# A change to a kernel

A Trainium2 kernel in Tile. Each change is traced through the code before it is run; then its result is given, and at the end why.

## The inputs

From the reference program:

~~~python
D_MODEL = 1024
BATCH = 1
SEQ = 1024
DEPTH = 1
CHUNK = 64
D_MIX = D_MODEL
RET_WIDTH = D_MIX // 2
RET_HEADS = 4
RET_DK = RET_WIDTH // RET_HEADS
RET_DV = RET_WIDTH // RET_HEADS
ROPE_BASE = 10000.0
GLA_WIDTH = D_MIX - RET_WIDTH
GLA_HEADS = 4
GLA_KEY_WIDTH = GLA_WIDTH // 2
GLA_DK = GLA_KEY_WIDTH // GLA_HEADS
GLA_DV = GLA_WIDTH // GLA_HEADS
GLA_GATE_RANK = 16
GLA_GATE_TAU = 16.0
D_FF = 4 * D_MODEL
LN_EPS = 1e-5
DEEPNORM_ALPHA = (2.0 * DEPTH) ** 0.25
DEEPNORM_BETA = (8.0 * DEPTH) ** -0.25
IN_SPLITS = (RET_WIDTH, RET_WIDTH, RET_WIDTH, RET_WIDTH,
             GLA_KEY_WIDTH, GLA_KEY_WIDTH, GLA_WIDTH, GLA_WIDTH, GLA_GATE_RANK)
D_IN_PROJ = sum(IN_SPLITS)
VALUE_SLOTS = (2, 6)
kernel_name = 'hybrid_retention_gla_deepnorm_adaln'
_first_inputs = setup_inputs
_narrow_inputs = setup_inputs
~~~

The reference program's inputs, by name, type and shape:

~~~text
x: float32 [1, 1024, 1024]
c: float32 [1, 1024]
w_ada: float32 [1, 1024, 6144]
b_ada: float32 [1, 6144]
w_in: float32 [1, 1024, 3600]
ret_norm_w: float32 [1, 512]
gla_gate_w: float32 [1, 16, 256]
gla_gate_b: float32 [1, 256]
gla_norm_w: float32 [1, 512]
w_out: float32 [1, 1024, 1024]
ln1_w: float32 [1, 1024]
ln1_b: float32 [1, 1024]
w_ff1: float32 [1, 1024, 4096]
w_ff2: float32 [1, 4096, 1024]
ln2_w: float32 [1, 1024]
ln2_b: float32 [1, 1024]
~~~

## The kernel

This version passes the check below.

~~~python
from contextlib import ExitStack
import numpy as np
import concourse.bass as bass
import concourse.tile as tile
from concourse import mybir
from concourse._compat import with_exitstack
F32 = mybir.dt.float32
F32R = mybir.dt.float32r
I32 = mybir.dt.int32
U32 = mybir.dt.uint32
AF = mybir.ActivationFunctionType
ALU = mybir.AluOpType
P = 128
D = 1024
SEQ = 1024
NT = SEQ // P
NK = D // P
HALF = 512
CHUNK = 64
EPS = 1e-5
ALPHA = 2.0 ** 0.25
D_FF = 4096
NSLOT = 86
NST = 6
C_ID = 0
C_TRI = 128
C_DEC = 256
C_QD = C_DEC + 512
C_M64 = C_QD + 512
C_LV = C_M64 + 128
LEVELS = (32, 16, 8, 4, 2, 1)
C_KD = C_LV + 128 * len(LEVELS)
C_N = C_KD + 4
O_RQ, O_RK, O_RV, O_RG, O_GQ, O_GK, O_GV, O_GG, O_GL = 0, 512, 1024, 1536, 2048, 2304, 2560, 3072, 3584
def shape_constants():
    half = 64
    inv = (1.0 / (np.float32(10000.0) ** np.linspace(0.0, 1.0, half, dtype=np.float32))).astype(np.float32)
    ang = np.arange(SEQ, dtype=np.float32)[None, :] * inv[:, None]
    cos = np.cos(ang.astype(np.float64)).astype(np.float32)
    sin = np.sin(ang.astype(np.float64)).astype(np.float32)
    cosT = np.concatenate([cos, cos], 0)
    sinT = np.concatenate([sin, -sin], 0)
    lg = np.log1p(-(2.0 ** (-5.0 - np.arange(4, dtype=np.float64))))
    i = np.arange(P)
    s, t = i[:, None], i[None, :]
    c = np.zeros((P, C_N), np.float32)
    c[:, C_ID:C_ID + P] = np.eye(P)
    c[:, C_TRI:C_TRI + P] = ((s <= t) & (s // CHUNK == t // CHUNK)) / 16.0
    for h in range(4):
        dec = np.exp(lg[h] * np.abs(s - t)) * (s // CHUNK <= t // CHUNK) * 128.0 ** -0.5
        c[:, C_DEC + P * h:C_DEC + P * (h + 1)] = dec
        c[:, C_QD + P * h:C_QD + P * (h + 1)] = (np.exp(lg[h] * (i + 1.0)) * 128.0 ** -0.5)[None, :]
        c[:, C_KD + h] = np.exp(lg[h] * (P - 1.0 - i))
    c[:, C_M64:C_M64 + P] = (s < 64) & (t >= 64)
    for n, h in enumerate(LEVELS):
        c[:, C_LV + P * n:C_LV + P * (n + 1)] = (s // (2 * h) == t // (2 * h)) & (s // h != t // h)
    gam = [float(np.exp(lg[h] * P)) for h in range(4)]
    return np.ascontiguousarray(cosT), np.ascontiguousarray(sinT), c, gam
@with_exitstack
def layer_kernel(ctx: ExitStack, tc, x, c, w_ada, b_ada, w_in, ret_norm_w, gla_gate_w, gla_gate_b,
                 gla_norm_w, w_out, ln1_w, ln1_b, w_ff1, w_ff2, ln2_w, ln2_b, cosT, sinT, cst, out, gam):
    nc = tc.nc
    V, A, G, T = nc.vector, nc.scalar, nc.gpsimd, nc.tensor
    cp = ctx.enter_context(tc.tile_pool(name="cp", bufs=1))
    sp = ctx.enter_context(tc.tile_pool(name="sp", bufs=NSLOT))
    st = ctx.enter_context(tc.tile_pool(name="st", bufs=NST))
    sm = ctx.enter_context(tc.tile_pool(name="sm", bufs=4))
    pj = ctx.enter_context(tc.tile_pool(name="pj", bufs=4, space=bass.MemoryType.PSUM))
    mx = ctx.enter_context(tc.tile_pool(name="mx", bufs=4, space=bass.MemoryType.PSUM))
    uid = [0]
    def nm(s):
        uid[0] += 1
        return f"{s}_{uid[0]}"
    def S(shape=(P, HALF), dt=F32, n="s"):
        return sp.tile(list(shape), dt, tag="S", name=nm(n))
    def stage(shape=(P, HALF)):
        return st.tile(list(shape), F32, tag="st", name=nm("st"))
    def pjt(shape=(P, HALF)):
        return pj.tile(list(shape), F32, tag="pj", name=nm("pj"))
    def mxt(shape=(P, HALF)):
        return mx.tile(list(shape), F32, tag="mx", name=nm("mx"))
    def small(n, tag, w=None, bufs=4, dt=F32):
        return sm.tile([P, n], dt, tag=tag, name=nm(tag), bufs=bufs)
    cst_sb = cp.tile([P, C_N], F32, tag="cst", name="cst_sb")
    nc.sync.dma_start(out=cst_sb[:, :C_DEC], in_=cst[:, :C_DEC])
    ident = cst_sb[:, C_ID:C_ID + P]
    tri = cst_sb[:, C_TRI:C_TRI + P]
    ones = cp.tile([P, P], F32, tag="ones", name="ones")
    V.memset(ones, 1.0)
    aux = cp.tile([64, P], F32, tag="aux", name="aux")
    nc.sync.dma_start(out=aux[0:48, :], in_=b_ada[0].rearrange("(r p) -> r p", p=P))
    nc.sync.dma_start(out=aux[48:56, :], in_=c[0].rearrange("(r p) -> r p", p=P))
    nc.sync.dma_start(out=aux[56:60, :], in_=ret_norm_w[0].rearrange("(r p) -> r p", p=P))
    nc.sync.dma_start(out=aux[60:64, :], in_=gla_norm_w[0].rearrange("(r p) -> r p", p=P))
    gw = cp.tile([17, 256], F32, tag="gw", name="gw")
    nc.sync.dma_start(out=gw[0:16, :], in_=gla_gate_w[0])
    nc.sync.dma_start(out=gw[16:17, :], in_=gla_gate_b)
    axp = mxt()
    T.transpose(out=axp[:, :64], in_=aux, identity=ident[:64, :64])
    colT = cp.tile([P, 64], F32, tag="colT", name="colT")
    V.tensor_copy(out=colT, in_=axp[:, :64])
    sc = cp.tile([P, 8], F32, tag="sc", name="sc")
    A.activation(sc, colT[:, 48:56], AF.Silu)
    mod = cp.tile([P, 32], F32, tag="mod", name="mod")
    def rsqrt(dst, var, n):
        v = small(n, f"rv{n}")
        y = small(n, f"ry{n}")
        t = small(n, f"rt{n}")
        V.tensor_scalar(out=v, in0=var, scalar1=EPS, scalar2=None, op0=ALU.add)
        V.tensor_scalar(out=y.bitcast(I32), in0=v.bitcast(I32), scalar1=-0.5, scalar2=float(0x5F3759DF),
                        op0=ALU.mult, op1=ALU.add)
        for i in range(3):
            V.scalar_tensor_tensor(out=t, in0=y, scalar=-0.5, in1=y, op0=ALU.mult, op1=ALU.mult)
            V.tensor_tensor(out=t, in0=t, in1=v, op=ALU.mult)
            V.scalar_tensor_tensor(out=dst if i == 2 else y, in0=t, scalar=1.5, in1=y, op0=ALU.add, op1=ALU.mult)
    def stats(parts, mv):
        bs = small(6 * len(parts), f"bs{len(parts)}")
        for i, a in enumerate(parts):
            V.bn_stats(out=bs[:, 6 * i:6 * i + 6], in_=a)
        V.bn_aggr(out=mv, in_=bs)
    def split(src, hi, lo, hi_eng=None, lo_eng=None):
        if hi_eng is V or hi_eng is G:
            hi_eng.tensor_copy(out=hi, in_=src)
        else:
            A.copy(out=hi, in_=src)
        (lo_eng or G).tensor_tensor(out=lo, in0=src, in1=hi.bitcast(F32), op=ALU.subtract)
    def mm3(ps, lh, ll, rh, rl, first, last):
        T.matmul(ps, lhsT=lh, rhs=rh, start=first, stop=False)
        T.matmul(ps, lhsT=lh, rhs=rl, start=False, stop=False)
        T.matmul(ps, lhsT=ll, rhs=rh, start=False, stop=last)
    wa = w_ada[0].rearrange("(k p) c -> k p c", p=P)
    def ada_load(cols, get):
        ws = []
        for k in range(NK):
            w = get()
            nc.sync.dma_start(out=w, in_=wa[k, :, cols:cols + HALF])
            ws.append(w)
        return ws
    def ada_sum(ws, ks):
        acc = S(n="ada")
        for n, k in enumerate(ks):
            if n == 0:
                V.tensor_scalar(out=acc, in0=ws[k], scalar1=sc[:, k:k + 1], scalar2=None, op0=ALU.mult)
            else:
                V.scalar_tensor_tensor(out=acc, in0=ws[k], scalar=sc[:, k:k + 1], in1=acc, op0=ALU.mult, op1=ALU.add)
        return acc
    def ada_cols(cols, dst, plus, get, npe=0):
        ws = ada_load(cols, get)
        acc = ada_sum(ws, range(npe, NK))
        ps = mxt()
        for j in range(4):
            o = slice(j * P, (j + 1) * P)
            T.matmul(ps[:, j:j + 1], lhsT=acc[:, o], rhs=ones[:, 0:1], start=True, stop=npe == 0)
            for k in range(npe):
                T.matmul(ps[:, j:j + 1], lhsT=ws[k][:, o], rhs=sc[:, k:k + 1], start=False, stop=k == npe - 1)
        b = cols // P
        V.scalar_tensor_tensor(out=dst, in0=ps[:, 0:4], scalar=plus, in1=colT[:, b:b + 4], op0=ALU.add, op1=ALU.add)
    def ada_row(cols, dst):
        acc = ada_sum(ada_load(cols, stage), range(NK))
        ps = mxt()
        T.matmul(ps, lhsT=ones, rhs=acc, start=True, stop=True)
        br = stage()
        nc.sync.dma_start(out=br, in_=b_ada[0:1, cols:cols + HALF].partition_broadcast(P))
        V.tensor_tensor(out=dst, in0=ps, in1=br, op=ALU.add)
    xT = [[None, None] for _ in range(NK)]
    def ln_x(h):
        xs, hs = [], []
        mv = small(8, "mvx", bufs=2)
        for j in range(4):
            t = 4 * h + j
            pr = []
            for q in range(2):
                a = S(n="x")
                nc.sync.dma_start(out=a, in_=x[0, t * P:(t + 1) * P, q * HALF:(q + 1) * HALF])
                pr.append(a)
            stats(pr, mv[:, 2 * j:2 * j + 2])
            xs.append(pr)
        mvv = mv.rearrange("p (j two) -> p j two", two=2)
        rs = small(4, "rsx", bufs=2)
        nb = small(4, "nbx", bufs=2)
        var = small(4, "varx", bufs=2)
        V.tensor_copy(out=var, in_=mvv[:, :, 1])
        rsqrt(rs, var, 4)
        V.scalar_tensor_tensor(out=nb, in0=mvv[:, :, 0], scalar=-1.0, in1=rs, op0=ALU.mult, op1=ALU.mult)
        for j in range(4):
            pr = []
            for q in range(2):
                a = S(n="xh")
                A.activation(a, xs[j][q], AF.Identity, bias=nb[:, j:j + 1], scale=rs[:, j:j + 1])
                pr.append(a)
            hs.append(pr)
        for k in range(NK):
            ps = pjt()
            for j in range(4):
                T.transpose(out=ps[:, j * P:(j + 1) * P], in_=hs[j][k // 4][:, (k % 4) * P:(k % 4 + 1) * P],
                            identity=ident)
            xT[k][h] = S(n="xT")
            A.copy(out=xT[k][h], in_=ps)
    uh = [[None, None] for _ in range(NK)]
    ul = [[None, None] for _ in range(NK)]
    def modulate(k, h, src, sh, s1):
        u = S(n="uf")
        V.tensor_scalar(out=u, in0=src, scalar1=s1, scalar2=sh, op0=ALU.mult, op1=ALU.add)
        uh[k][h] = S(dt=F32R, n="uh")
        ul[k][h] = S(dt=F32R, n="ul")
        split(u, uh[k][h], ul[k][h], lo_eng=V)
    ln_x(0)
    ada_cols(1024, mod[:, 8:12], 1.0, S, 4)
    ada_cols(0, mod[:, 0:4], 0.0, S, 4)
    for k in range(4):
        modulate(k, 0, xT[k][0], mod[:, k:k + 1], mod[:, 8 + k:9 + k])
    wi = w_in[0].rearrange("(k p) c -> p k c", p=P)
    def load_w(ranges, kk):
        n = sum(r[1] for r in ranges)
        hi, lo = [], []
        for k in range(0, NK, kk):
            w = stage((P, kk, n))
            o = 0
            for a, m in ranges:
                nc.sync.dma_start(out=w[:, :, o:o + m], in_=wi[:, k:k + kk, a:a + m])
                o += m
            th, tl = S((P, kk, n), F32R, "wh"), S((P, kk, n), F32R, "wl")
            split(w, th, tl)
            hi += [th[:, i, :] for i in range(kk)]
            lo += [tl[:, i, :] for i in range(kk)]
        return hi, lo
    W = {}
    order = []
    for kind in ("gqk0", "gqk1", "rqk0", "rqk1", "rqk2", "rqk3"):
        i = int(kind[3])
        for q, base in ((("gq", O_GQ), ("gk", O_GK)) if kind[0] == "g" else (("rq", O_RQ), ("rk", O_RK))):
            W[q, i] = [(base + P * i, P)], 4
    W["gv", 0] = [(O_GV, 256), (O_GL, 16)], 1
    W["gv", 1] = [(O_GV + 256, 256)], 2
    for i in range(2):
        W["rv", i] = [(O_RV + 256 * i, 256)], 2
        W["gg", i] = [(O_GG + 256 * i, 256)], 2
        W["rg", i] = [(O_RG + 256 * i, 256)], 2
    order = [("gv", 0), ("gq", 0), ("gk", 0), ("gq", 1), ("gk", 1), ("gv", 1), ("rv", 0), ("rq", 0), ("rk", 0),
             ("rq", 1), ("rk", 1), ("rv", 1), ("rq", 2), ("rk", 2), ("rq", 3), ("rk", 3),
             ("gg", 0), ("gg", 1), ("rg", 0), ("rg", 1)]
    loaded = {}
    def take(key, ahead=1):
        n = order.index(key)
        for u in order[:n + 1 + ahead]:
            if u not in loaded:
                loaded[u] = load_w(*W[u])
        return loaded[key]
    take(("gv", 0), 2)
    ln_x(1)
    ada_cols(1536, mod[:, 12:16], 1.0, S, 4)
    ada_cols(512, mod[:, 4:8], 0.0, S, 4)
    for h in range(2):
        for k in range(NK):
            if uh[k][h] is None:
                modulate(k, h, xT[k][h], mod[:, k:k + 1], mod[:, 8 + k:9 + k])
    nc.sync.dma_start(out=cst_sb[:, C_DEC:], in_=cst[:, C_DEC:])
    def token_major(w, t, ps):
        h, o = t // 4, (t % 4) * P
        for k in range(NK):
            mm3(ps, uh[k][h][:, o:o + P], ul[k][h][:, o:o + P], w[0][k], w[1][k], k == 0, k == NK - 1)
    def feature_major(key):
        w = take(key, 2)
        ps = [pjt(), pjt()]
        for k in range(NK):
            for h in range(2):
                mm3(ps[h], w[0][k], w[1][k], uh[k][h], ul[k][h], k == 0, k == NK - 1)
        return ps
    def values(key):
        w = take(key)
        res = []
        for tp in range(4):
            ps = pjt((P, 2, 256))
            for j in range(2):
                token_major(w, 2 * tp + j, ps[:, j, :])
            v = S((P, 2, 256), n="v")
            A.copy(out=v, in_=ps)
            res.append(v)
        return res
    def values_and_gate():
        w = take(("gv", 0))
        res, lr = [], []
        for tp in range(4):
            v = S((P, 2, 256), n="v")
            for j in range(2):
                ps = pjt((P, 272))
                token_major(w, 2 * tp + j, ps)
                A.copy(out=v[:, j, :], in_=ps[:, :256])
                g = small(16, "glr", bufs=8)
                V.tensor_copy(out=g, in_=ps[:, 256:])
                lr.append(g)
            res.append(v)
        return res, lr
    la = [None] * 4
    def gate_logits(lr):
        for h in range(2):
            ps = mxt()
            for j in range(4):
                T.transpose(out=ps[:16, j * P:(j + 1) * P], in_=lr[4 * h + j], identity=ident)
            gT = sm.tile([32, HALF], F32, tag="gT", name=nm("gT"), bufs=1)
            V.memset(gT, 1.0)
            V.tensor_copy(out=gT[:16], in_=ps[:16])
            for tp in range(2):
                zp = mxt((P, 2, 256))
                for j in range(2):
                    o = (2 * tp + j) * P
                    T.matmul(zp[:, j, :], lhsT=gT[:17, o:o + P], rhs=gw, start=True, stop=True)
                e = S((P, 2, 256), n="e")
                A.activation(e, zp, AF.Abs)
                A.activation(e, e, AF.Exp, scale=-1.0)
                A.activation(e, e, AF.Ln, bias=1.0)
                l = S((P, 2, 256), n="la")
                V.scalar_tensor_tensor(out=l, in0=zp, scalar=0.0, in1=e, op0=ALU.min, op1=ALU.subtract)
                la[2 * h + tp] = l
    gq = [[None, None], [None, None]]
    gk = [[None, None], [None, None]]
    def gla_qk(blk):
        for key, dst, s in (("gq", gq, 0.125), ("gk", gk, 1.0)):
            ps = feature_major((key, blk))
            for h in range(2):
                dst[blk][h] = S(n="gqk")
                A.activation(dst[blk][h], ps[h], AF.Copy, scale=s)
    gstate = [None, None]
    on = [[None, None] for _ in range(NK)]
    def gla(blk, h, gv):
        q, k = gq[blk][h], gk[blk][h]
        bp = mxt()
        for j in range(4):
            T.matmul(bp[:, j * P:(j + 1) * P], lhsT=la[2 * h + j // 2][:, j % 2, blk * P:(blk + 1) * P], rhs=tri,
                     start=True, stop=True)
        b, eb = S(n="b"), S(n="eb")
        A.copy(out=b, in_=bp)
        A.activation(eb, bp, AF.Exp)
        b3 = b.rearrange("p (n u) -> p n u", u=CHUNK)
        eb3 = eb.rearrange("p (n u) -> p n u", u=CHUNK)
        ek = S(n="ek")
        G.tensor_tensor(out=ek.rearrange("p (n u) -> p n u", u=CHUNK),
                        in0=b3[:, :, CHUNK - 1:CHUNK].broadcast_to([P, 8, CHUNK]), in1=b3, op=ALU.subtract)
        A.activation(ek, ek, AF.Exp)
        qB, kB = S(n="qB"), S(n="kB")
        V.tensor_tensor(out=qB, in0=q, in1=eb, op=ALU.mult)
        V.tensor_tensor(out=kB, in0=k, in1=ek, op=ALU.mult)
        am = [S(n="am"), S(n="am")]
        def scores(ka, qa, put):
            for hd in range(2):
                r = slice(64 * hd, 64 * hd + 64)
                ps = mxt()
                for j in range(4):
                    o = slice(j * P, (j + 1) * P)
                    T.matmul(ps[:, o], lhsT=ka[r, o], rhs=qa[r, o], start=True, stop=True)
                put(am[hd].rearrange("p (j t) -> p j t", t=P), ps.rearrange("p (j t) -> p j t", t=P))
        def cmask(o):
            return cst_sb[:, o:o + P].unsqueeze(1).broadcast_to([P, 4, P])
        def overlay(o):
            return lambda a, ps: V.copy_predicated(out=a, mask=cmask(o).bitcast(U32), data=ps)
        scores(kB, qB, lambda a, ps: V.tensor_tensor(out=a, in0=ps, in1=cmask(C_M64), op=ALU.mult))
        scores(k, q, overlay(C_ID))
        for n, u in enumerate(LEVELS):
            e = S(n="E")
            bv = b.rearrange("p (n u) -> p n u", u=2 * u)
            ev = e.rearrange("p (n u) -> p n u", u=2 * u)
            nb = HALF // (2 * u)
            ref = bv[:, :, u - 1:u].broadcast_to([P, nb, u])
            G.tensor_tensor(out=ev[:, :, :u], in0=ref, in1=bv[:, :, :u], op=ALU.subtract)
            G.tensor_tensor(out=ev[:, :, u:], in0=bv[:, :, u:], in1=ref, op=ALU.subtract)
            A.activation(e, e, AF.Exp)
            qe, ke = S(n="qe"), S(n="ke")
            V.tensor_tensor(out=qe, in0=q, in1=e, op=ALU.mult)
            V.tensor_tensor(out=ke, in0=k, in1=e, op=ALU.mult)
            scores(ke, qe, overlay(C_LV + P * n))
        eb4 = eb.rearrange("p (j c u) -> p j c u", c=2, u=CHUNK)
        qI, kI = S(n="qI"), S(n="kI")
        for src, dst, c0 in ((qB, qI, 0), (kB, kI, 1)):
            s4 = src.rearrange("p (j c u) -> p j c u", c=2, u=CHUNK)
            d4 = dst.rearrange("p (j c u) -> p j c u", c=2, u=CHUNK)
            G.tensor_copy(out=d4[:, :, c0, :], in_=s4[:, :, c0, :])
            G.tensor_tensor(out=d4[:, :, 1 - c0, :], in0=s4[:, :, 1 - c0, :],
                            in1=eb4[:, :, c0, CHUNK - 1:CHUNK].broadcast_to([P, 4, CHUNK]), op=ALU.mult)
        dt = small(4, "gdt", bufs=4)
        G.tensor_tensor(out=dt, in0=eb4[:, :, 0, CHUNK - 1], in1=eb4[:, :, 1, CHUNK - 1], op=ALU.mult)
        kp = mxt()
        for j in range(4):
            T.transpose(out=kp[:, j * P:(j + 1) * P], in_=kI[:, j * P:(j + 1) * P], identity=ident)
        kt = S(n="kt")
        A.copy(out=kt, in_=kp)
        op = [mxt((P, 4, P)), mxt((P, 4, P))]
        for j in range(4):
            t = 4 * h + j
            o = slice(j * P, (j + 1) * P)
            vt = gv[t // 2][:, t % 2, :]
            for hd in range(2):
                r = slice(64 * hd, 64 * hd + 64)
                if t > 0:
                    T.matmul(op[hd][:, j, :], lhsT=qI[r, o], rhs=gstate[blk][r, :], start=True, stop=False)
                T.matmul(op[hd][:, j, :], lhsT=am[hd][:, o], rhs=vt[:, hd * P:(hd + 1) * P], start=t == 0, stop=True)
            if t < NT - 1:
                up = mxt()
                for hd in range(2):
                    T.matmul(up[64 * hd:64 * hd + 64, :P], lhsT=kt[:, j * P + 64 * hd:j * P + 64 * hd + 64],
                             rhs=vt[:, hd * P:(hd + 1) * P], start=True, stop=True)
                ns = small(P, f"gs{blk}", bufs=2)
                if t == 0:
                    V.tensor_copy(out=ns, in_=up[:, :P])
                else:
                    V.scalar_tensor_tensor(out=ns, in0=gstate[blk], scalar=dt[:, j:j + 1], in1=up[:, :P],
                                           op0=ALU.mult, op1=ALU.add)
                gstate[blk] = ns
        for hd in range(2):
            sq = S((P, 4, P), n="sq")
            A.activation(sq, op[hd], AF.Square, scale=128.0 ** -0.5)
            ms, rs = small(4, "ms"), small(4, "grs")
            V.tensor_reduce(out=ms, in_=sq, axis=mybir.AxisListType.X, op=ALU.add)
            rsqrt(rs, ms, 4)
            g = S((P, 4, P), n="go")
            V.tensor_tensor(out=g, in0=op[hd], in1=rs.unsqueeze(2).broadcast_to([P, 4, P]), op=ALU.mult)
            on[4 + 2 * blk + hd][h] = g
    rstate = [None] * 4
    cs = []
    def load_rope():
        for src in (cosT, sinT):
            for h in range(2):
                a = S(n="rope")
                nc.sync.dma_start(out=a, in_=src[:, h * HALF:(h + 1) * HALF])
                cs.append(a)
    def retention_qk(hd):
        res = [[], []]
        for key in ("rq", "rk"):
            pss = feature_major((key, hd))
            for h, ps in enumerate(pss):
                t1, t2 = S(n="t1"), S(n="t2")
                V.tensor_tensor(out=t1, in0=ps, in1=cs[h], op=ALU.mult)
                V.tensor_tensor(out=t2[0:64], in0=ps[64:128], in1=cs[2 + h][64:128], op=ALU.mult)
                V.tensor_tensor(out=t2[64:128], in0=ps[0:64], in1=cs[2 + h][0:64], op=ALU.mult)
                G.tensor_tensor(out=t1, in0=t1, in1=t2, op=ALU.add)
                res[h].append(t1)
        return res
    def retention(hd, h, q, k, rv):
        qd = S(n="qd")
        G.tensor_tensor(out=qd.rearrange("p (j t) -> p j t", t=P), in0=q.rearrange("p (j t) -> p j t", t=P),
                        in1=cst_sb[:, C_QD + P * hd:C_QD + P * (hd + 1)].unsqueeze(1).broadcast_to([P, 4, P]),
                        op=ALU.mult)
        ps, kp = mxt((P, 4, P)), mxt()
        for j in range(4):
            o = slice(j * P, (j + 1) * P)
            T.matmul(ps[:, j, :], lhsT=k[:, o], rhs=q[:, o], start=True, stop=True)
            T.transpose(out=kp[:, o], in_=k[:, o], identity=ident)
        s = S((P, 4, P), n="rs")
        V.tensor_tensor(out=s, in0=ps,
                        in1=cst_sb[:, C_DEC + P * hd:C_DEC + P * (hd + 1)].unsqueeze(1).broadcast_to([P, 4, P]),
                        op=ALU.mult)
        kt = S(n="rkt")
        A.activation(kt, kp, AF.Copy, scale=cst_sb[:, C_KD + hd:C_KD + hd + 1])
        op = mxt((P, 4, P))
        mv = small(8, "rmv")
        for j in range(4):
            t = 4 * h + j
            o = slice(j * P, (j + 1) * P)
            ve = rv[t // 2][:, t % 2, (hd % 2) * P:(hd % 2 + 1) * P]
            if t > 0:
                T.matmul(op[:, j, :], lhsT=qd[:, o], rhs=rstate[hd], start=True, stop=False)
            T.matmul(op[:, j, :], lhsT=s[:, j, :], rhs=ve, start=t == 0, stop=True)
            if t < NT - 1:
                up = mxt()
                T.matmul(up[:, :P], lhsT=kt[:, o], rhs=ve, start=True, stop=True)
                ns = small(P, f"rst{hd}", bufs=2)
                if t == 0:
                    V.tensor_copy(out=ns, in_=up[:, :P])
                else:
                    V.scalar_tensor_tensor(out=ns, in0=rstate[hd], scalar=gam[hd], in1=up[:, :P],
                                           op0=ALU.mult, op1=ALU.add)
                rstate[hd] = ns
        for j in range(4):
            stats([op[:, j, :]], mv[:, 2 * j:2 * j + 2])
        mvv = mv.rearrange("p (j two) -> p j two", two=2)
        var, rs = small(4, "rvar"), small(4, "rrs")
        V.tensor_copy(out=var, in_=mvv[:, :, 1])
        rsqrt(rs, var, 4)
        r = S((P, 4, P), n="ro")
        for j in range(4):
            V.tensor_scalar(out=r[:, j, :], in0=op[:, j, :], scalar1=mv[:, 2 * j:2 * j + 1], scalar2=rs[:, j:j + 1],
                            op0=ALU.subtract, op1=ALU.mult)
        on[hd][h] = r
    mh = [[None, None] for _ in range(NK)]
    ml = [[None, None] for _ in range(NK)]
    def gates(kind, pr):
        w = take((("rg", "gg")[kind], pr))
        for h in range(2):
            ms = []
            for tp in range(2):
                ps = pjt((P, 2, 2, P))
                for j in range(2):
                    token_major(w, 4 * h + 2 * tp + j, ps[:, j, :, :].rearrange("p a b -> p (a b)"))
                g = S((P, 2, 2, P), n="sg")
                A.activation(g, ps, AF.Silu)
                m = S((P, 2, 2, P), n="mix")
                for i in range(2):
                    G.tensor_tensor(out=m[:, :, i, :], in0=g[:, :, i, :],
                                    in1=on[4 * kind + 2 * pr + i][h][:, 2 * tp:2 * tp + 2, :], op=ALU.mult)
                ms.append(m)
            for i in range(2):
                kb = 4 * kind + 2 * pr + i
                tp_ = mxt()
                for j in range(4):
                    T.transpose(out=tp_[:, j * P:(j + 1) * P], in_=ms[j // 2][:, j % 2, i, :], identity=ident)
                mh[kb][h], ml[kb][h] = S(dt=F32R, n="mh"), S(dt=F32R, n="ml")
                split(tp_, mh[kb][h], ml[kb][h], lo_eng=V)
    row = {}
    def rowt(name):
        row[name] = [S(n=name), S(n=name)]
        return row[name]
    gv0, lr = values_and_gate()
    gate_logits(lr)
    gla_qk(0)
    gla_qk(1)
    gla(0, 0, gv0)
    gv1 = values(("gv", 1))
    gla(0, 1, gv0)
    rv0 = values(("rv", 0))
    gla(1, 0, gv1)
    load_rope()
    r0 = retention_qk(0)
    gla(1, 1, gv1)
    r1 = retention_qk(1)
    retention(0, 0, *r0[0], rv0)
    retention(0, 1, *r0[1], rv0)
    rv1 = values(("rv", 1))
    retention(1, 0, *r1[0], rv0)
    retention(1, 1, *r1[1], rv0)
    r2 = retention_qk(2)
    g1 = rowt("g1")
    ada_row(2048, g1[0])
    retention(2, 0, *r2[0], rv1)
    retention(2, 1, *r2[1], rv1)
    ada_row(2560, g1[1])
    r3 = retention_qk(3)
    gates(1, 0)
    retention(3, 0, *r3[0], rv1)
    retention(3, 1, *r3[1], rv1)
    ada_cols(3072, mod[:, 16:20], 0.0, stage)
    gates(1, 1)
    ada_cols(3584, mod[:, 20:24], 0.0, stage)
    ada_cols(4096, mod[:, 24:28], 1.0, stage)
    gates(0, 0)
    ada_cols(4608, mod[:, 28:32], 1.0, stage)
    oh = [[None, None] for _ in range(NK)]
    ol = [[None, None] for _ in range(NK)]
    def load_out():
        for k in (4, 5, 6, 7, 0, 1, 2, 3):
            for q in range(2):
                w = stage()
                nc.sync.dma_start(out=w, in_=w_out[0, k * P:(k + 1) * P, q * HALF:(q + 1) * HALF])
                V.scalar_tensor_tensor(out=w, in0=w, scalar=colT[:, 56 + k:57 + k], in1=g1[q],
                                       op0=ALU.mult, op1=ALU.mult)
                oh[k][q], ol[k][q] = S(dt=F32R, n="oh"), S(dt=F32R, n="ol")
                split(w, oh[k][q], ol[k][q])
    def bcast_rows(name, src):
        r = rowt(name)
        for q in range(2):
            nc.sync.dma_start(out=r[q], in_=src[0:1, q * HALF:(q + 1) * HALF].partition_broadcast(P))
    gates(0, 1)
    load_out()
    bcast_rows("ln1_w", ln1_w)
    bcast_rows("ln1_b", ln1_b)
    acc = [[None, None] for _ in range(NT)]
    def normed(parts, dst_dt="xn"):
        mv, rs, nb = small(2, "mv"), small(1, "rs1"), small(1, "nb1")
        stats(parts, mv)
        rsqrt(rs, mv[:, 1:2], 1)
        V.scalar_tensor_tensor(out=nb, in0=mv[:, 0:1], scalar=-1.0, in1=rs, op0=ALU.mult, op1=ALU.mult)
        res = []
        for a in parts:
            r = S(n=dst_dt)
            A.activation(r, a, AF.Identity, bias=nb, scale=rs)
            res.append(r)
        return res
    def out_tile(t):
        h, o = t // 4, slice((t % 4) * P, (t % 4 + 1) * P)
        ys = []
        for q in range(2):
            xr = stage()
            nc.sync.dma_start(out=xr, in_=x[0, t * P:(t + 1) * P, q * HALF:(q + 1) * HALF])
            ps = pjt()
            for k in (4, 5, 6, 7, 0, 1, 2, 3):
                mm3(ps, mh[k][h][:, o], ml[k][h][:, o], oh[k][q], ol[k][q], k == 4, k == 3)
            y = S(n="y")
            V.scalar_tensor_tensor(out=y, in0=xr, scalar=ALPHA, in1=ps, op0=ALU.mult, op1=ALU.add)
            ys.append(y)
        xn = normed(ys)
        for q in range(2):
            G.tensor_tensor(out=xn[q], in0=xn[q], in1=row["ln1_w"][q], op=ALU.mult)
            a = S(n="acc")
            G.tensor_tensor(out=a, in0=xn[q], in1=row["ln1_b"][q], op=ALU.add)
            acc[t][q] = a
        return normed(acc[t], "x1n")
    def u2_half(h, xs):
        for k in range(NK):
            ps = mxt()
            for j in range(4):
                T.transpose(out=ps[:, j * P:(j + 1) * P], in_=xs[j][k // 4][:, (k % 4) * P:(k % 4 + 1) * P],
                            identity=ident)
            modulate(k, h, ps, mod[:, 16 + k:17 + k], mod[:, 24 + k:25 + k])
    xs = [out_tile(t) for t in range(4)]
    u2_half(0, xs)
    g2 = rowt("g2")
    ada_row(5120, g2[0])
    ada_row(5632, g2[1])
    xs = [out_tile(t) for t in range(4, 8)]
    u2_half(1, xs)
    NC = D_FF // 256
    w1v = w_ff1[0].rearrange("(kk k p) c -> kk p k c", p=P, k=2)
    FW1, FW2 = {}, {}
    def load_ff1(i):
        hi, lo = [], []
        for kk in range(4):
            w = stage((P, 2, 256))
            nc.sync.dma_start(out=w, in_=w1v[kk, :, :, 256 * i:256 * (i + 1)])
            th, tl = S((P, 2, 256), F32R, "wh"), S((P, 2, 256), F32R, "wl")
            split(w, th, tl)
            hi += [th[:, 0, :], th[:, 1, :]]
            lo += [tl[:, 0, :], tl[:, 1, :]]
        FW1[i] = hi, lo
    def load_ff2(i):
        hi, lo = [], []
        for fb in range(2):
            f = 2 * i + fb
            for q in range(2):
                w = stage()
                nc.sync.dma_start(out=w, in_=w_ff2[0, f * P:(f + 1) * P, q * HALF:(q + 1) * HALF])
                G.tensor_tensor(out=w, in0=w, in1=g2[q], op=ALU.mult)
                th, tl = S(dt=F32R, n="w2h"), S(dt=F32R, n="w2l")
                split(w, th, tl)
                hi.append(th)
                lo.append(tl)
        FW2[i] = hi, lo
    hh, hl = {}, {}
    def ff1(i, h):
        w = FW1[i]
        for fb in range(2):
            ps = pjt()
            o = slice(fb * P, (fb + 1) * P)
            for k in range(NK):
                mm3(ps, w[0][k][:, o], w[1][k][:, o], uh[k][h], ul[k][h], k == 0, k == NK - 1)
            r = S(n="r")
            A.activation(r, ps, AF.Relu)
            A.activation(r, r, AF.Square)
            a, b = S(dt=F32R, n="hh"), S(dt=F32R, n="hl")
            split(r, a, b, hi_eng=V, lo_eng=V)
            hh[i, fb, h], hl[i, fb, h] = a, b
    def ff2(i, t):
        h, o = t // 4, slice((t % 4) * P, (t % 4 + 1) * P)
        w = FW2[i]
        for q in range(2):
            ps = mxt()
            for fb in range(2):
                mm3(ps, hh[i, fb, h][:, o], hl[i, fb, h][:, o], w[0][2 * fb + q], w[1][2 * fb + q], fb == 0, fb == 1)
            if i == 0:
                V.scalar_tensor_tensor(out=acc[t][q], in0=acc[t][q], scalar=ALPHA, in1=ps, op0=ALU.mult, op1=ALU.add)
            else:
                V.tensor_tensor(out=acc[t][q], in0=acc[t][q], in1=ps, op=ALU.add)
    def final(t):
        xn = normed(acc[t])
        for q in range(2):
            G.tensor_tensor(out=xn[q], in0=xn[q], in1=row["ln2_w"][q], op=ALU.mult)
            V.tensor_tensor(out=xn[q], in0=xn[q], in1=row["ln2_b"][q], op=ALU.add)
            nc.sync.dma_start(out=out[0, t * P:(t + 1) * P, q * HALF:(q + 1) * HALF], in_=xn[q])
    load_ff1(0)
    load_ff2(0)
    load_ff1(1)
    ff1(0, 0)
    ff1(0, 1)
    bcast_rows("ln2_w", ln2_w)
    bcast_rows("ln2_b", ln2_b)
    for i in range(NC):
        if i + 1 < NC:
            load_ff2(i + 1)
            if i + 2 < NC:
                load_ff1(i + 2)
            ff1(i + 1, 0)
            ff1(i + 1, 1)
        for t in range(NT):
            ff2(i, t)
            if i == NC - 1:
                final(t)
_INS = ['x', 'c', 'w_ada', 'b_ada', 'w_in', 'ret_norm_w', 'gla_gate_w', 'gla_gate_b', 'gla_norm_w', 'w_out',
        'ln1_w', 'ln1_b', 'w_ff1', 'w_ff2', 'ln2_w', 'ln2_b']
def kernel(**inputs):
    import concourse.bacc as bacc
    from concourse.bass_utils import run_bass_kernel_spmd
    nc = bacc.Bacc("TRN2", target_bir_lowering=False, num_devices=1)
    cosT, sinT, cst, gam = shape_constants()
    arrays, args = {}, []
    named = [(n, np.ascontiguousarray(inputs[n])) for n in _INS]
    named += [("cosT", cosT), ("sinT", sinT), ("cst", cst)]
    for name, a in named:
        arrays[f"in_{name}"] = a
        args.append(nc.dram_tensor(f"in_{name}", a.shape, mybir.dt.from_np(a.dtype), kind="ExternalInput").ap())
    args.append(nc.dram_tensor("out_0", (1, SEQ, D), F32, kind="ExternalOutput").ap())
    with tile.TileContext(nc) as tc:
        layer_kernel(tc, *args, gam)
    r = run_bass_kernel_spmd(nc, [arrays], core_ids=[0])
    return r.results[0]["out_0"]
~~~

## The check

Each version is built for the chip and then run in the instruction-level simulator with its race detector on. The run must end, and the outputs must be finite and agree with the reference within bounds. A version can fail by a data race, a semaphore race, a deadlock, NaN or inf, wrong values, a read of memory that it has not written, or a refusal by the build. The simulator fills memory that was never written with NaN and refuses most reads of bytes that still belong to an earlier tile. Tile gives a tile its slot at its first write; tiles of one tag take their slots in the order in which the code first writes them, while other ready work may be reordered; a deadlock over slots is found when the kernel is built.

## Change 1, to the kernel above

~~~diff
--- before.py
+++ after.py
@@ -146,15 +146,17 @@
         return acc
     def ada_cols(cols, dst, plus, get, npe=0):
         ws = ada_load(cols, get)
-        acc = ada_sum(ws, range(npe, NK))
         ps = mxt()
-        for j in range(4):
-            o = slice(j * P, (j + 1) * P)
-            T.matmul(ps[:, j:j + 1], lhsT=acc[:, o], rhs=ones[:, 0:1], start=True, stop=npe == 0)
-            for k in range(npe):
-                T.matmul(ps[:, j:j + 1], lhsT=ws[k][:, o], rhs=sc[:, k:k + 1], start=False, stop=k == npe - 1)
+        for k in range(npe):
+            T.matmul(ps[0:1, :], lhsT=sc[:, k:k + 1], rhs=ws[k], start=k == 0, stop=False)
+        T.matmul(ps[0:1, :], lhsT=ones[:, 0:1], rhs=ada_sum(ws, range(npe, NK)), start=npe == 0, stop=True)
+        r = small(HALF, "arow", bufs=1)
+        A.copy(out=r[0:1, :], in_=ps[0:1, :])
+        pt = mxt()
+        for j in range(4):
+            T.matmul(pt[:, j:j + 1], lhsT=r[0:1, j * P:(j + 1) * P], rhs=ones[0:1, 0:1], start=True, stop=True)
         b = cols // P
-        V.scalar_tensor_tensor(out=dst, in0=ps[:, 0:4], scalar=plus, in1=colT[:, b:b + 4], op0=ALU.add, op1=ALU.add)
+        V.scalar_tensor_tensor(out=dst, in0=pt[:, 0:4], scalar=plus, in1=colT[:, b:b + 4], op0=ALU.add, op1=ALU.add)
     def ada_row(cols, dst):
         acc = ada_sum(ada_load(cols, stage), range(NK))
         ps = mxt()
@@ -204,11 +206,6 @@
         uh[k][h] = S(dt=F32R, n="uh")
         ul[k][h] = S(dt=F32R, n="ul")
         split(u, uh[k][h], ul[k][h], lo_eng=V)
-    ln_x(0)
-    ada_cols(1024, mod[:, 8:12], 1.0, S, 4)
-    ada_cols(0, mod[:, 0:4], 0.0, S, 4)
-    for k in range(4):
-        modulate(k, 0, xT[k][0], mod[:, k:k + 1], mod[:, 8 + k:9 + k])
     wi = w_in[0].rearrange("(k p) c -> p k c", p=P)
     def load_w(ranges, kk):
         n = sum(r[1] for r in ranges)
@@ -236,7 +233,7 @@
         W["rv", i] = [(O_RV + 256 * i, 256)], 2
         W["gg", i] = [(O_GG + 256 * i, 256)], 2
         W["rg", i] = [(O_RG + 256 * i, 256)], 2
-    order = [("gv", 0), ("gq", 0), ("gk", 0), ("gq", 1), ("gk", 1), ("gv", 1), ("rv", 0), ("rq", 0), ("rk", 0),
+    order = [("gq", 0), ("gk", 0), ("gv", 0), ("gq", 1), ("gk", 1), ("gv", 1), ("rv", 0), ("rq", 0), ("rk", 0),
              ("rq", 1), ("rk", 1), ("rv", 1), ("rq", 2), ("rk", 2), ("rq", 3), ("rk", 3),
              ("gg", 0), ("gg", 1), ("rg", 0), ("rg", 1)]
     loaded = {}
@@ -246,13 +243,14 @@
             if u not in loaded:
                 loaded[u] = load_w(*W[u])
         return loaded[key]
-    take(("gv", 0), 2)
+    ln_x(0)
     ln_x(1)
-    ada_cols(1536, mod[:, 12:16], 1.0, S, 4)
-    ada_cols(512, mod[:, 4:8], 0.0, S, 4)
-    for h in range(2):
-        for k in range(NK):
-            if uh[k][h] is None:
+    take(("gq", 0))
+    for b in range(2):
+        ada_cols(1024 + HALF * b, mod[:, 8 + 4 * b:12 + 4 * b], 1.0, S, 4)
+        ada_cols(HALF * b, mod[:, 4 * b:4 + 4 * b], 0.0, S, 4)
+        for k in range(4 * b, 4 * b + 4):
+            for h in range(2):
                 modulate(k, h, xT[k][h], mod[:, k:k + 1], mod[:, 8 + k:9 + k])
     nc.sync.dma_start(out=cst_sb[:, C_DEC:], in_=cst[:, C_DEC:])
     def token_major(w, t, ps):
@@ -508,9 +506,9 @@
     def rowt(name):
         row[name] = [S(n=name), S(n=name)]
         return row[name]
+    gla_qk(0)
     gv0, lr = values_and_gate()
     gate_logits(lr)
-    gla_qk(0)
     gla_qk(1)
     gla(0, 0, gv0)
     gv1 = values(("gv", 1))
~~~

### Trace

1. Hunks in order.
 - `ada_cols`: products go to row 0 of one PSUM bank (tag mx), then are copied to a new SBUF tile `r` (tag "arow", bufs=1, 2048 B per partition). Four K=1 matmuls turn it into columns of a second mx bank `pt`, from which `dst` is formed.
 - The early `ln_x(0)`, two `ada_cols` and four `modulate` calls are removed.
 - `order` now begins gq0, gk0, gv0.
 - `take(("gv", 0), 2)` becomes `ln_x(0)`, `ln_x(1)`, `take(("gq", 0))`, and the `ada_cols`/`modulate` loop over b.
 - `gla_qk(0)` moves ahead of `values_and_gate()`.

2. `ada_cols` with npe=4: is the sum correct? k=0..3 issue `T.matmul(ps[0:1, :], lhsT=sc[:, k:k + 1], rhs=ws[k], start=k == 0, stop=False)`: K=128, M=1, N=512 fp32, exactly one 2 KiB bank. Then lhsT `ones[:, 0:1]` with `ada_sum(ws, range(4, 8))` adds the rest, start=False, stop=True. Row 0 holds the sum over all eight k blocks. No other group opens in that bank before the stop, so no start clears its bits midway. The argument `ada_sum` is evaluated after the four matmuls are issued and before the fifth, so `acc` is written first.

3. npe=0 (the later calls with `stage`): the k loop is empty and the last matmul has `start=npe == 0`, True, so the bank is overwritten and not accumulated on stale bits. The loads take eight `stage` tiles on 6 slots. Does the seventh DMA block forever? It waits for ws[0], whose only reader is the first `V.tensor_scalar` of `ada_sum`. That op needs ws[0], sc and an S slot, none of which depends on DMA seven. Reads then free slots in turn.

4. Transposing back: `A.copy(out=r[0:1, :], in_=ps[0:1, :])` writes row 0 only; `lhsT=r[0:1, j * P:(j + 1) * P]` reads row 0 only, K=1, M=128, with `ones[0:1, 0:1]`, N=1. Output `pt[p, j]` = r[0, 128j+p]. For j=0 that is columns 0..127, for j=3 384..511: the layout `colT[:, b:b + 4]` expects, b = cols//128. Unwritten rows 1..127 of `r` are not touched. Each of the four matmuls has start=True. The Trainium skill's PSUM page says this clears the bank's bits and leaves the data, and no later column accumulates, so columns 0..2 survive. The VectorE instruction has one PSUM input, `pt`, and SBUF `colT`.

5. Legality: start partitions are 0 throughout, TensorE reads SBUF and writes PSUM, ScalarE reads PSUM and writes fp32 SBUF. All operands are fp32. A stationary operand of one column is small but addresses partition 0 only.

6. "arow" with one slot: the second call's `A.copy` waits for the first call's four matmuls, which wait only on the first copy and an mx bank. mx has 4 banks; `ps` is released by the copy and `pt` by the V op. No wait points to a later call.

7. Space, since the pools are nearly full. cp, 32 B rounding: cst 2180*4 = 8720 → 8736; ones 512; aux 512; gw 1024; colT 256; sc 32; mod 128: 11200. sp: 86*2048 = 176128. st: 6*2048 = 12288. Subtotal 199616.
 sm: rv/ry/rt for n=4 and n=1, 6*4*32 = 768; bs2 4*64 = 256; bs1 128; mvx, rsx, nbx, varx 4*2*32 = 256; glr 8*64 = 512; gT 2048; gdt 128; gs0, gs1 2048; ms, grs 256; rst0..3 4096; rmv 128; rvar, rrs 256; mv, rs1, nb1 384. Sum 11264. Before: 210880.
 With arow 2048: 212928. 208 KiB is 212992, so 64 B remain. It fits, narrowly. The skill's SBUF page writes "≈208 KiB", as 224 less 16, which is 212992 exactly. PSUM stays at 4+4 banks.

8. S slots in the new order. After both `ln_x`: 16 xT live (x and xh tiles, at most 16 per call, are freed by activations and transposes). `take(("gq", 0))` has ahead=1, so `order[:2]`: gq0 and gk0, 2 chunks each, 8 tiles: 24. b=0: two `ada_cols` add 18 at most: 42, released without later S writes. Modulates add 16 uh/ul plus passing `u`, and free 8 xT. b=1: 8 xT + 16 + 8 W + 18 = 50. After: 32 u + 8 W = 40.

9. `gla_qk(0)`: key gq0, index 0, ahead 2 loads gv0 (kk=1, 16 tiles): 56, plus 2 results. Key gk0, index 1, loads gq1, 4 more: at most 64 even before releases. After: 32 + 16 + 4 + 4 = 56. `values_and_gate`: index 2, `order[:4]`, nothing new; 4 v, then 16 gv0 freed: 44. Gate: la 4 plus e: 48. `gla_qk(1)`: gq1 index 3 loads gk1 (4) and gv1 (8): 60; gk1 index 4 loads rv0 (8). End: 32+4+4+8+8+8 = 64. All under 86. From index 3 on, `order` is unchanged, so later occupancy is that of the earlier version.

10. gv0's 8 stage tiles on 6 slots: each is released by its own `split`, which precedes the next load in program order. glr has 8 slots for 8 tiles held until `gate_logits`.

11. Moved reads: is every `mod` column written before `modulate`? b=0 writes 8:12 and 0:4, k=0..3 reads 0..3 and 8..11. b=1 writes 12:16 and 4:8, k=4..7 reads 4..7 and 12..15. xT[k][h] exists for both h because both `ln_x` calls precede. `wi`, `W`, `load_w`, `take` are defined before the first use. All 16 uh/ul pairs are set before `gla_qk(0)`. The loop name `b` is local in `ada_cols`, `gla` and `ff1`, so nothing captures it.

12. `gla_qk(0)` before the gate: it needs W, uh and ul only; `la` is read first in `gla(0, 0, gv0)`, after `gate_logits`. pj needs 2 banks per call. The late `cst_sb[:, C_DEC:]` DMA keeps its place ahead of every reader, and Tile supplies the wait.

13. Weighing: no ordering fault, stale read or slot cycle was found, and the arithmetic is the same sum in another order. The riskiest new access is the one-slot `r` tile, for its space: 212928 of 212992 bytes, closed by `bufs=1`. Its row-0 use is closed by the `r[0:1, ...]` slices on both sides. The forecast is a pass, with the residual risk in the 64 B margin.

Verdict before the run: it passes the check (chance of passing: 87 in 100).

### Result

The version was refused by the build.

~~~text
ValueError: Not enough space for pool "sm" with 13 kb per partition, max_allocated=0 in MemoryType.SB. There was 12.90625 kb per partition left
  Pool allocated at kernel.py:67
  line 697, in kernel: layer_kernel(tc, *args, gam)
~~~

## Trying a fix

The build refuses pool "sm": it asks for 13 kb, 13312 bytes per partition, and 12.90625 kb, 13216 bytes, is left. It is 96 bytes short. Step 7 counts "sm" exactly, 11264 + 2048, but reckons 212992 - 199616 = 13376 bytes left for it, 160 more than the message gives; likely something outside the counted tiles takes those. The 2048 bytes come from `r = small(HALF, "arow", bufs=1)`, whose tag is new and takes a full row of 512 fp32 values on every partition. A repair has to place `r` without a new reservation. The "st" slots already have 2048 bytes each, and every stage tile written before `r` has its last reader earlier in the code. The S slots would also serve, but are fuller.

~~~diff
--- before.py
+++ after.py
@@ -151,5 +151,5 @@
             T.matmul(ps[0:1, :], lhsT=sc[:, k:k + 1], rhs=ws[k], start=k == 0, stop=False)
         T.matmul(ps[0:1, :], lhsT=ones[:, 0:1], rhs=ada_sum(ws, range(npe, NK)), start=npe == 0, stop=True)
-        r = small(HALF, "arow", bufs=1)
+        r = stage()
         A.copy(out=r[0:1, :], in_=ps[0:1, :])
         pt = mxt()
~~~

Without "arow", "sm" is back at 11264 bytes, 1952 below the 13216 left, and "st" keeps its six slots. The new risk is a slot cycle: `r` now queues with the weight loads. Its slot is freed by four matmuls that need only the copy and an earlier-released mx bank, and no earlier instruction needs a later stage tile. What remains is a fault behind the refusal, in the one-row matmuls or the new order of `S` tiles, which steps 4 and 8 count as sound. Chance of passing: 88 in 100.

The patched version passed the check.

The pass confirms that the kernel builds without the "arow" tag and gives correct values; it does not show what takes the 160 bytes, and the patched version was not run on a chip. The patch cures the fault and keeps the whole change. It gives up some freedom: later stage tiles are first written after `r`, so weight loads can wait behind its copy. The sentence "A repair has to place `r` without a new reservation" is too strict: freeing enough bytes elsewhere in the SBUF pools, at least 96, would also answer the message. Giving `gT`, also 2048 bytes, a slot of `st` or `sp` in place of its own would be such a repair; it was not tried.

## Why change 1 failed

The deciding rule comes from the message: all slots of all SBUF pools open at the same time must together fit in what the builder offers, and a new tag without `offset=` reserves its own slot even if the tile is used only for a moment. The Trainium skill's SBUF page gives the size only as "≈208 KiB". Before the change, `ada_cols` had no row tile, so `sm` held nothing for one and the pools fitted with room to spare.

On a chip. The build refuses this version, so no program exists and nothing reaches a chip.

The trace in hindsight. Step 7 went wrong at its last comparison; its sums for the pools are right. It took "208 KiB is 212992, so 64 B remain" as the limit and argued that 224 less 16 is that number exactly. The page marks the figure as approximate, and nothing printed before the run shows that the builder offers every byte of it. With 199616 bytes in the other pools, the message puts the limit at 212832, and the total of 212928 is over it.

The exact limit could not be read from the code or from that page, but the added 2048 bytes could be read from the one and the mark "≈" from the other. Step 13 named this tile as the riskiest for its space and then closed it with `bufs=1`, which keeps the growth to one slot and does not show that it fits. The last sentence of step 5 holds for the output only: the one-column stationary operand `sc[:, k:k + 1]` reads all 128 partitions. This did not decide the result.

The patched version keeps the matmuls and the order of steps 2 to 4, 8 and 9, and its pass bears them out as far as the check reaches.

To carry over. When a change adds a tag, more slots or a larger tile to a pool of a kernel that nearly fills SBUF, add the pools in bytes and treat 208 KiB on trn2 as approximate: a remainder of a few dozen bytes does not show that the build will accept it.
